# A change to a kernel

A Trainium2 kernel in raw Bass. Each change is traced through the code before it is run; then its result is given, and at the end why.

## The inputs

From the reference program:

~~~python
D_MODEL = 1024
BATCH = 1
SEQ = 256
DEPTH = 1
HG_HEADS = 4
HG_DK = 128
HG_DV = 128
HG_KEY_WIDTH = HG_HEADS * HG_DK
HG_WIDTH = HG_HEADS * HG_DV
HG_CHUNK = 64
MB_HEADS = 8
MB_DH = 64
MB_WIDTH = MB_HEADS * MB_DH
MB_BLOCK = 256
MB_TOPK = 3
MB_QCHUNK = 16
REL_BUCKETS = 32
REL_MAX_DIST = 128
N_GROUPS = 4
EXPERTS_PER_GROUP = 8
N_EXPERTS = N_GROUPS * EXPERTS_PER_GROUP
TOP_K = 2
EXPERT_HIDDEN = 512
MOE_BLOCK = 128
DN_ALPHA = (2.0 * DEPTH) ** 0.25
DN_BETA = (8.0 * DEPTH) ** -0.25
NORM_EPS = 1e-5
IN_SIZES = (HG_KEY_WIDTH, HG_KEY_WIDTH, HG_WIDTH, HG_WIDTH, MB_WIDTH, MB_WIDTH, MB_WIDTH, D_MODEL, D_MODEL)
IN_COLS = sum(IN_SIZES)
DEPTH_2 = 2
N_MIXERS = 4
N_META = 16
Q_BLOCK = 128
EPS = 1e-6
POOL_WINDOWS = (2, 4, 8, 16)
N_POOL_GROUPS = len(POOL_WINDOWS)
POOL_GROUP = D_MODEL // N_POOL_GROUPS
N_HEADS = 16
HEAD_DIM = D_MODEL // N_HEADS
MLA_HEADS = 16
MLA_Q_RANK = 384
MLA_KV_RANK = 256
MLA_NOPE = 64
MLA_ROPE = 32
MLA_V = 64
ROPE_THETA = 10000.0
def setup_inputs(seed=0):
    out = dict(first_inputs(seed))
    for name, value in second_inputs(seed + 1).items():
        if name != "x":
            out[name + "_2"] = value
    return out
def setup_inputs(seed=0):
    import zlib
    import numpy as np
    out = dict(_drawn_inputs(seed))
    spreads = {}
    factors = {'b_in': 3.787,
     'lb_logits': 5.752,
     'hg_norm_g': 3.24,
     'rel_bias': 3.893,
     'b_group': 4.096,
     'b_expert': 7.213,
     'ln2_b': 13.742,
     'norm_mix_2': 3.107,
     'norm_ffn_2': 3.443,
     'pool_scale_2': 3.699,
     'final_norm_2': 8.03}
    for name, (base, spread) in spreads.items():
        noise = np.random.default_rng([zlib.crc32(name.encode()), seed]).standard_normal(out[name].shape)
        drawn = base * np.exp(spread * noise) if base else spread * noise
        out[name] = __import__('jax').numpy.asarray(drawn.astype(out[name].dtype))
    for name, factor in factors.items():
        out[name] = (out[name] * factor).astype(out[name].dtype)
    return out
~~~

## The kernel

This version passes the check below. Parts that the changes do not touch are left out, as marked.

~~~python
import math
import numpy as np
import concourse.bass as bass
from concourse import mybir
F32 = mybir.dt.float32
F32R = mybir.dt.float32r
U32 = mybir.dt.uint32
I32 = mybir.dt.int32
ALU = mybir.AluOpType
ACT = mybir.ActivationFunctionType
AX = mybir.AxisListType.X
D = 1024
S = 256
NMETA = 16
L = S + NMETA
DFF = 2816
ALPHA = 2.0 ** 0.25
CAP = 64
KEEP = 40
NE = 32
OVR = S - KEEP
FAR = 1.0e6
BANDW = 416
POOLW = 4 * BANDW + 8 * L
HIDE = -(2.0 ** 99)
ATILES = ((0, 0, 256, 0), (128, 112, 144, 256), (256, 240, 16, 400))
AW = 416
CM = {}
# ... lines 29 to 33 left out
CMW = _at
PC = {}
# ... lines 36 to 39 left out
PCW = _at
# ... lines 41 to 43 left out
    def put(name, a):
        o, w = CM[name]
        cm[:, o:o + w] = a
# ... lines 47 to 86 left out
class Queue:
    def __init__(self, eng, sem):
        self.eng, self.sem, self.n, self.seen = eng, sem, 0, {}
    def wait(self, *tokens):
        for t in tokens:
            if t is not None and self.seen.get(t[0].name, 0) < t[1]:
                self.seen[t[0].name] = t[1]
                self.eng.wait_ge(t[0], t[1])
    def go(self, f):
        self.n += 1
        f(self.eng).then_inc(self.sem, 1)
        return self.sem, self.n
    def quiet(self, f):
        f(self.eng)
def build(nc, t, out):
    sems = []
    def sem(name):
        s = nc.alloc_semaphore(name)
        sems.append(s)
        return s
    pe, act, dve, pool, sp = (Queue(q, sem(n)) for q, n in (
        (nc.tensor, "s_pe"), (nc.scalar, "s_act"), (nc.vector, "s_dve"), (nc.gpsimd, "s_pool"), (nc.sync, "s_sp")))
    dma_count = {}
    def dma(q, dst, src, s, **kw):
        dma_count[s.name] = dma_count.get(s.name, 0) + 16
        q.quiet(lambda e: e.dma_start(dst, src, **kw).then_inc(s, 16))
        return s, dma_count[s.name]
    base = (nc.sbuf_base + 63) // 64 * 64
    KB = 1024
    def sb(name, cols, at, dt=F32, rows=128):
        return nc.alloc_sbuf_tensor_at(name, [rows, cols], dt, offset=base + at)
    def view(x, off, dims, p0=0, rows=128):
        a = x[:, :]
        w = a.ap[0][0]
        return bass.AP(tensor=a.tensor, offset=p0 * w + off, ap=[[w, rows]] + [list(v) for v in dims])
    PS = nc.alloc_psum_tensor("PS", [128, 4096], F32)
    def bank(b, off, *dims, p0=0, rows=128):
        return view(PS, 512 * b + off, dims, p0, rows)
    free = [None] * 8
    def mm(o, a, b, start, stop, last=False, **kw):
        f = lambda e: e.matmul(o, a, b, start=start, stop=stop, **kw)
        return pe.go(f) if last else pe.quiet(f)
    RN, HN = 6, 3
    raw = [sb(f"raw{i}", 2048, 8 * KB * i) for i in range(RN)]
    hi = [sb(f"hi{i}", 2048, 48 * KB + 8 * KB * i, F32R) for i in range(HN)]
    lo = [sb(f"lo{i}", 2048, 72 * KB + 8 * KB * i, F32R) for i in range(HN)]
# ... lines 133 to 136 left out
    A0 = 105 * KB
    def con(name, off=0, w=None, p0=0, rows=128):
        o, cw = CM[name]
        return view(cm, o + off, [[1, w or cw]], p0, rows)
    def par(name, i=0, w=1):
        return view(pc, PC[name][0] + i, [[1, w]])
    def warm(tok, x, off, n):
        pe.wait(tok, free[7])
        for i in range(n):
            r = mm(bank(7, 0, [1, 256]), view(x, off, [[1, 128]]), view(x, off, [[1, 256]]), True, True, last=(i == n - 1))
        free[7] = r
    units = []
    def tcols(w, rows, c0, n):
        return w[rows[0]:rows[1], c0:c0 + n].rearrange("(c p) n -> p c n", p=128)
    win = t["w_in"]
    for nm in ("f", "q", "i", "mq", "mk", "mv", "g"):
        c0 = {"q": 0, "f": 512, "i": 1024, "g": 1536, "mq": 2048, "mk": 2560, "mv": 3072}[nm]
        for j in range(2):
            units.append((nm, j, tcols(win, (0, D), c0 + 256 * j, 256), 256, 8))
    for nm, c0 in (("ga", 3584), ("gb", 4608)):
        for j in range(4):
            units.append((nm, j, tcols(win, (0, D), c0 + 256 * j, 256), 256, 8))
    for nm in ("w_proj_a", "w_proj_b"):
        for j in range(2):
            units.append((nm, j, tcols(t[nm], (0, 512), 512 * j, 512), 512, 4))
    for j in range(4):
        units.append(("w_out", j, tcols(t["w_out"], (0, D), 256 * j, 256), 256, 8))
    def gu(e):
        for j in range(4):
            units.append(("gu", (e, j), tcols(t["w_gate_up"][e], (256 * j, 256 * j + 256), 0, 1024), 1024, 2))
    def dn(e):
        for j in range(2):
            units.append(("dn", (e, j), tcols(t["w_down"][e], (256 * j, 256 * j + 256), 0, 1024), 1024, 2))
    for e in range(NE):
        gu(e)
# ... lines 172 to 174 left out
    def ffn_units(i):
        for f in range(11):
            units.append(("fg", (i, f), tcols(t["ffn_w_gate"][i], (0, D), 256 * f, 256), 256, 8))
            units.append(("fu", (i, f), tcols(t["ffn_w_up"][i], (0, D), 256 * f, 256), 256, 8))
        for c in range(4):
            for k in range(3):
                n = 8 if k < 2 else 6
                units.append(("fd", (i, c, k), tcols(t["ffn_w_down"][i], (1024 * k, 1024 * k + 128 * n), 256 * c, 256), 256, n))
    units.append(("pw", 0, t["pool_w"].rearrange("g (c p) n -> p (g c) n", p=128), 256, 8))
    ffn_units(0)
    for j in range(4):
        for i in range(3):
            units.append(("qkv", (i, j), tcols(t["sb_w_qkv"], (0, D), 1024 * i + 256 * j, 256), 256, 8))
    for j in range(4):
        units.append(("wo", j, tcols(t["sb_w_o"], (0, 768), 256 * j, 256), 256, 6))
    units.append(("wo", 4, tcols(t["sb_w_o"], (768, 1024), 0, 1024), 1024, 2))
    ffn_units(1)
    NU = len(units)
    s_raw = [sem(f"s_raw{i}") for i in range(RN)]
    loaded, hi_tok, lo_tok, used = {}, {}, {}, {}
    E0 = next(i for i, u in enumerate(units) if u[0] == "gu")
    EN = 5
    rbuf = lambda i: extra[i - E0] if E0 <= i < E0 + EN else raw[(i if i < E0 else i - EN) % RN]
    s_ex = [sem(f"s_ex{i}") for i in range(EN)]
    P0 = next(i for i, u in enumerate(units) if u[0] == "pw")
    s_g = [sem(f"s_g{i}") for i in range(4)]
    extra = {}
    def load(i):
        if i >= NU:
            return
        _, _, src, n, c = units[i]
        if i == P0:
            sp.wait((s_g[3], 16))
        prev = i - RN - EN if E0 + EN <= i < E0 + EN + RN else i - RN
        if prev >= 0:
            sp.wait(hi_tok[prev], lo_tok[prev])
        loaded[i] = dma(sp, view(rbuf(i), 0, [[n, c], [1, n]]), src, s_raw[(i if i < E0 else i - EN) % RN])
    state = {"prepped": 0, "next": 0}
    def prep():
        i = state["prepped"]
        if i >= NU:
            return
        state["prepped"] += 1
        kind, _, _, n, c = units[i]
        r, h, l = (view(x, 0, [[1, n * c]]) for x in (rbuf(i), hi[i % HN], lo[i % HN]))
        hf = view(hi[i % HN], 0, [[1, n * c]]).bitcast(F32)
        act.wait(loaded[i], used.get(i - HN))
        hi_tok[i] = act.go(lambda e: e.copy(h, r))
        q = pool if kind == "dn" and units[i][1][1] == 0 and i < P0 - 4 or i in (E0 + 1, E0 + 2, P0, P0 + 1, P0 + 2) else dve
        q.wait(loaded[i], hi_tok[i], used.get(i - HN))
        lo_tok[i] = q.go(lambda e: e.tensor_tensor(l, r, hf, ALU.subtract))
        if i < E0:
            load(i + RN if i + RN < E0 else i + RN + EN)
        elif i >= E0 + EN:
            load(i + RN)
    class Unit:
        pass
    def take(kind, tag, ahead=2):
        i = state["next"]
        state["next"] += 1
        assert units[i][0] == kind and units[i][1] == tag, (units[i][:2], kind, tag)
        while state["prepped"] <= min(i + ahead, NU - 1 if i >= P0 else P0 - 1):
            prep()
        pe.wait(hi_tok[i], lo_tok[i])
        u = Unit()
        n = units[i][3]
        u.i = i
        u.h = lambda k, c0, w: view(hi[i % HN], n * k + c0, [[1, w]])
        u.l = lambda k, c0, w: view(lo[i % HN], n * k + c0, [[1, w]])
        return u
    def release(u, tok):
        used[u.i] = tok
    def stationary_w(u, o, m, ks, xh, xl, start=True, stop=True, need=None):
        for n, k in enumerate(ks):
            if need is not None:
                pe.wait(*need[k])
            a, b = start and n == 0, stop and n == len(ks) - 1
            mm(o, u.h(n, 128 * m, 128), xh(k), a, False)
            mm(o, u.h(n, 128 * m, 128), xl(k), False, False)
            tok = mm(o, u.l(n, 128 * m, 128), xh(k), False, b, last=(n == len(ks) - 1))
        return tok
    def moving_w(u, o, c0, w, ks, xh, xl, start=True, stop=True):
        for n, k in enumerate(ks):
            a, b = start and n == 0, stop and n == len(ks) - 1
            mm(o, xh(k), u.h(n, c0, w), a, False)
            mm(o, xl(k), u.h(n, c0, w), False, False)
            tok = mm(o, xh(k), u.l(n, c0, w), False, b, last=(n == len(ks) - 1))
        return tok
    at = A0
    def area(name, cols, dt=F32, rows=128):
        nonlocal at
        x = sb(name, cols, at, dt, rows)
        at += 4 * cols
        return x
    XH, XL = area("XH", 2048, F32R), area("XL", 2048, F32R)
    QT, BT, KT, VA, GT = (area(n, 1024) for n in ("QT", "BT", "KT", "VA", "GT"))
    MQ, MK, MV = (area(n, 1024) for n in ("MQ", "MK", "MV"))
    SGA, SGB = area("SGA", 2048), area("SGB", 2048)
    D0, D1 = area("D0", 1024), area("D1", 1024)
    at -= 4096
    SL = area("SL", 1024)
    QE, KE = area("QE", 1024), area("KE", 1024)
    AA0, AA1 = area("AA0", 1024), area("AA1", 512)
    TT = [area(f"TT{i}", 512) for i in range(2)]
    PT = area("PT", 768)
# ... lines 280 to 282 left out
    SCN = sb("SCN", 1024, A0 + 4 * (2048 * 2 + 1024 * 8 + 4096 + 1024))
# ... lines 284 to 287 left out
    d_tab = nc.dram_tensor("d_tab", (8, 384), F32).ap()
    d_o = nc.dram_tensor("d_o", (NE * OVR, D), F32).ap()
    d_y = nc.dram_tensor("d_y", (NE * KEEP, D), F32).ap()
    s_x, s_c, s_p, s_r, s_scn, s_hot, s_xt = (sem(n) for n in ("s_x", "s_c", "s_p", "s_r", "s_scn", "s_hot", "s_xt"))
    s_x1 = sem("s_x1")
    tx = []
    for n in range(2):
        half = lambda x: view(x, 1024 * n, [[1, 1024]])
        tx.append(dma(act if n else sp, half(xraw), t["xT"][:, 1024 * n:1024 * n + 1024], (s_x, s_x1)[n]))
    load(0)
    load(1)
    tp = dma(act, pc[:, :], t["pc"], s_p)
    load(2)
    tscn = dma(act, SCN[:, :], t["scan"], s_scn)
    tr = dma(act, rowp[:, :], t["rows"], s_r)
    dma(act, rbs[:, :], t["rb"], s_hot)
    thot = dma(act, hot[:, :], t["hot"], s_hot)
    load(3)
    tcm = dma(act, cm[:, :], t["cm"], s_c)
    load(4)
    load(5)
    xs_ready = {}
    for n in range(2):
# ... lines 311 to 338 left out
    LB, OLB = 24, 28
# ... lines 340 to 342 left out
    def project_t(nm, j, evac):
        b = nproj[0] % 3
        nproj[0] += 1
        u = take(nm, j)
        pe.wait(free[b])
        for m in range(2):
            tok = stationary_w(u, bank(b, 256 * m, [1, 256]), m, range(8), xh, xl, need=xs_ready)
        release(u, tok)
        free[b] = evac(b, tok)
    def project_n(nm, j, row, evac):
        b = nproj[0] % 3
        nproj[0] += 1
        u = take(nm, j)
        pe.wait(free[b], txh, txl, tr, tcm)
        for i in range(2):
            o = bank(b, 256 * i, [1, 256])
            mm(o, con("ones", p0=0, rows=1), view(rowp, row + 256 * j, [[1, 256]], rows=1), True, False)
            tok = moving_w(u, o, 0, 256, range(8), xht(i), xlt(i), start=False)
        release(u, tok)
        free[b] = evac(b, tok)
    fk = {}
    def evac_f(j):
        def f(b, tok):
            act.wait(tok, tp, nb)
            for m in range(2):
                h = 2 * j + m
                act.go(lambda e: e.activation(view(BT, 256 * h, [[1, 256]]), bank(b, 256 * m, [1, 256]), ACT.Sigmoid, bias=par("b_in", 4 + h)))
                r = act.go(lambda e: e.activation(view(KT, 256 * h, [[1, 256]]), bank(b, 256 * m, [1, 256]), ACT.Sigmoid, bias=sm(32 + h), scale=-1.0))
                dve.wait(r, tlb)
                fk["k", h] = dve.go(lambda e: e.tensor_scalar(view(KT, 256 * h, [[1, 256]]), view(KT, 256 * h, [[1, 256]]), sm(OLB + h), None, ALU.mult))
                fk["f", h] = dve.go(lambda e: e.tensor_scalar(view(BT, 256 * h, [[1, 256]]), view(BT, 256 * h, [[1, 256]]), sm(OLB + h), sm(LB + h), ALU.mult, ALU.add))
            return r
        return f
    def evac_act(dst, bcol, func, key):
        def f(b, tok):
            act.wait(tok, tp)
            for m in range(2):
                r = act.go(lambda e, m=m: e.activation(dst(m), bank(b, 256 * m, [1, 256]), func, bias=par("b_in", bcol + m)))
            fk[key] = r
            return r
        return f
    def evac_tok(dst, key):
        def f(b, tok):
            dve.wait(tok)
            r = dve.go(lambda e: e.tensor_copy(dst, bank(b, 0, [256, 2], [1, 256])))
            fk[key] = r
            return r
        return f
    project_t("f", 0, evac_f(0))
    project_t("f", 1, evac_f(1))
    s_tab = sem("s_tab")
    s_tt = [sem("s_tt0"), sem("s_tt1")]
    pe.wait(thot)
    tk = mm(bank(7, 0, [1, 384], rows=8), rbs[:, :], hot[:, :], True, True, last=True)
# ... lines 397 to 399 left out
    act.wait(tk)
    ttab = dma(act, d_tab, wtab[:, :], s_tab)
    def toeplitz(pair, q):
        return dma(q, view(TT[pair % 2], 0, [[256, 2], [1, 256]]),
                   bass.AP(tensor=d_tab.tensor, offset=768 * pair, ap=[[1, 128], [384, 2], [1, 256]]), s_tt[pair % 2])
    act.wait(fk["f", 3])
# ... lines 406 to 408 left out
    DE = [D0, D1]
    LV = [128, 64, 32, 16, 8, 4, 2, 1, 0]
# ... lines 411 to 441 left out
    def level_m(n):
        m, d = LV[n], DE[n % 2]
        dve.wait(lev.get(("e", n)), fk["q", 1], fk["k", 3], fk["k", 1], lev.get("pe"), tz)
        if m == 128:
            lh = lambda x, o: view(x, o, [[256, 4], [1, 128]])
            dve.go(lambda e: e.tensor_tensor(lh(KE, 0), lh(KT, 0), lh(d, 0), ALU.mult))
            r = dve.go(lambda e: e.tensor_tensor(lh(QE, 128), lh(QT, 128), lh(d, 128), ALU.mult))
        elif m:
            half = lambda x, o: view(x, o, [[2 * m, 512 // m], [1, m]])
            dve.go(lambda e: e.tensor_tensor(half(KE, 0), half(KT, 0), half(d, 0), ALU.mult))
# ... lines 452 to 494 left out
    tt_tok = {0: toeplitz(0, pool), 1: toeplitz(1, pool)}
    for n, f in enumerate(work[1:]):
        if n < len(LV):
            level_m(n)
        f()
        if n < len(LV):
            level_s(n)
        if n + 2 < len(LV):
            level_d(n + 2)
    for h in range(4):
        dve.wait(fk["g", h // 2])
        fk["gn"] = dve.go(lambda e, h=h: e.tensor_scalar(view(GT, 256 * h, [[1, 256]]), view(GT, 256 * h, [[1, 256]]), par("hgn", h), None, ALU.mult))
    def gate(nm, j, c0, dst):
        project_t(nm, j, evac_act(lambda m: view(dst, 256 * (2 * j + m), [[1, 256]]), c0 + 2 * j, ACT.Sigmoid, (nm, j)))
    OT = sb("OT", 1024, A0 + 4 * (2048 * 2 + 1024 * 8 + 4096))
    SQ = QE
    OAH = sb("OAH", 1024, A0 + 4 * (2048 * 2), F32R)
    OAL = sb("OAL", 1024, A0 + 4 * (2048 * 2 + 1024), F32R)
    OBH = sb("OBH", 1024, A0 + 4 * (2048 * 2 + 2048), F32R)
    OBL = sb("OBL", 1024, A0 + 4 * (2048 * 2 + 3072), F32R)
# ... lines 515 to 521 left out
    to = dve.go(lambda e: e.tensor_copy(OT[:, :], bank(5, 0, [1, 1024])))
# ... lines 523 to 549 left out
    pool.wait(toh, tol)
    txt = dma(pool, view(xtok, 0, [[1024, 2], [1, 1024]]), t["x"][0].rearrange("(i p) n -> p i n", p=128), s_xt)
    gate("ga", 2, 28, SGA)
    gate("ga", 3, 28, SGA)
    moba = {"pt": [None, None], "sl": tol}
    def moba_scores(g):
        pe.wait(fk["mq", 0], fk["mq", 1], fk["mk", 0], fk["mk", 1], free[3], free[4])
        for a in range(2):
            p0 = 64 * a
            mq = lambda i: view(MQ, 256 * g + 128 * i, [[1, 128]], p0, 64)
            mm(bank(3 + a, 0, [1, 128]), mq(0), view(MK, 256 * g, [[1, 128]], p0, 64), True, True)
            r = mm(bank(3 + a, 128, [1, 256]), mq(1), view(MK, 256 * g, [[1, 256]], p0, 64), True, True, last=(a == 1))
        x = TT[g % 2]
        dve.wait(r, tt_tok[g], moba["sl"], moba["pt"][0], moba["pt"][1])
        r0 = dve.go(lambda e: e.scalar_tensor_tensor(view(SL, 0, [[384, 2], [1, 128]]), bank(3, 0, [512, 2], [1, 128]), 0.125,
                                                     view(x, 127, [[256, 2], [-1, 128]]), ALU.mult, ALU.add))
        r1 = dve.go(lambda e: e.scalar_tensor_tensor(view(SL, 128, [[384, 2], [1, 256]]), bank(3, 128, [512, 2], [1, 256]), 0.125,
                                                     view(x, 255, [[256, 2], [-1, 256]]), ALU.mult, ALU.add))
        free[3] = free[4] = r1
        if g + 2 < 4:
            pool.wait(r1)
            tt_tok[g + 2] = toeplitz(g + 2, pool)
        dve.wait(r1)
        dve.go(lambda e: e.tensor_reduce(sm(64, 2), view(SL, 0, [[384, 2], [1, 128]]), AX, ALU.max))
        r = dve.go(lambda e: e.tensor_reduce(sm(66, 2), view(SL, 128, [[384, 2], [1, 256]]), AX, ALU.max))
        dve.wait(r)
        r = dve.go(lambda e: e.tensor_scalar(sm(68, 4), sm(64, 4), -1.0, None, ALU.mult))
        act.wait(r)
        for a in range(2):
            for i in range(2):
                s = view(SL, 384 * a + 128 * i, [[1, 128 + 128 * i]])
                r = act.go(lambda e, s=s, c=68 + 2 * i + a, z=72 + 2 * i + a: e.activation(s, s, ACT.Exp, bias=sm(c), accum_out=sm(z)))
        dve.wait(r)
        r = dve.go(lambda e: e.reciprocal(sm(76, 4), sm(72, 4)))
        dve.wait(r)
        for a in range(2):
            for i in range(2):
                s = view(SL, 384 * a + 128 * i, [[1, 128 + 128 * i]])
                r = dve.go(lambda e, s=s, c=76 + 2 * i + a: e.tensor_scalar(s, s, sm(c), None, ALU.mult))
        moba["p"] = r
    def moba_out(g):
        pe.wait(moba["p"], tcm, free[5], free[6], free[7])
        tr_ = []
        for a in range(2):
            for c, s in ((0, 0), (128, 128), (256, 256)):
                r = pe.go(lambda e, c=c, s=s, a=a: e.transpose(bank(5 + a, c, [1, 128]), view(SL, 384 * a + s, [[1, 128]]), con("ident")))
            q = act if a else dve
            q.wait(r, moba.get("pv"))
            f = (lambda e, a=a: e.copy(view(PT, 384 * a, [[1, 384]]), bank(5 + a, 0, [1, 384]))) if a else \
                (lambda e, a=a: e.tensor_copy(view(PT, 384 * a, [[1, 384]]), bank(5 + a, 0, [1, 384])))
            free[5 + a] = q.go(f)
            tr_.append(free[5 + a])
            moba["pt"][a] = r
        pe.wait(*tr_)
        pe.wait(fk["mv", 0], fk["mv", 1])
        for a in range(2):
            h = 2 * g + a
            mm(bank(7, 0, [1, 256], p0=64 * a, rows=64), view(MV, 64 * h, [[1, 64]]), view(PT, 384 * a, [[1, 256]]), True, False)
            r = mm(bank(7, 128, [1, 128], p0=64 * a, rows=64), view(MV, 512 + 64 * h, [[1, 64]]), view(PT, 384 * a + 256, [[1, 128]]), False, True, last=(a == 1))
        moba["pv"] = r
        act.wait(r, tol)
        rh = act.go(lambda e: e.copy(view(OBH, 256 * g, [[1, 256]]), bank(7, 0, [1, 256])))
        dve.wait(rh)
        free[7] = dve.go(lambda e: e.tensor_tensor(view(OBL, 256 * g, [[1, 256]]), bank(7, 0, [1, 256]),
                                                   view(OBH, 256 * g, [[1, 256]]).bitcast(F32), ALU.subtract))
        moba["hl"] = (rh, free[7])
    moba_scores(0)
    for g in range(4):
        gate("gb", g, 36, SGB)
        moba_out(g)
        if g < 3:
            moba_scores(g + 1)
    def load_extra(n, off, *toks):
        extra[n] = sb(f"EX{n}", 2048, A0 + off * KB)
        _, _, src, w, c = units[E0 + n]
        sp.wait(*toks)
        loaded[E0 + n] = dma(sp, view(extra[n], 0, [[w, c], [1, w]]), src, s_ex[n])
    load_extra(0, 40, moba["hl"][1], moba["p"], moba["pv"])
    load_extra(2, 80)
    load_extra(3, 64)
    load_extra(4, 88)
    MXH = sb("MXH", 2048, A0, F32R)
    MXL = sb("MXL", 2048, A0 + 8192, F32R)
    xdone = used[state["next"] - 1]
    mix, mix_need = {}, {}
    for w, src, sg, need in (("w_proj_a", (OAH, OAL), SGA, (toh, tol)), ("w_proj_b", (OBH, OBL), SGB, moba["hl"])):
        for j in range(2):
            b = 0 if j == 0 else 2
            u = take(w, j)
            pe.wait(*need)
            pe.wait(free[b], free[b + 1])
            for m in range(4):
                tok = stationary_w(u, bank(b + m // 2, 256 * (m % 2), [1, 256]), m, range(4),
                                   lambda k: view(src[0], 256 * k, [[1, 256]]), lambda k: view(src[1], 256 * k, [[1, 256]]))
            release(u, tok)
            dve.wait(tok, fk["ga", 3], fk["gb", 3])
            for n in range(2):
                at2 = 1024 * j + 512 * n
                s = view(sg, at2, [[1, 512]])
                r = dve.go(lambda e: e.tensor_tensor(s, bank(b + n, 0, [1, 512]), s, ALU.mult))
                free[b + n] = r
                if w == "w_proj_b":
# ... lines 652 to 666 left out
    LG = sb("LG", 1024, A0 + 56 * KB)
    LBT = sb("LBT", 1024, A0 + 60 * KB)
    s_ln, s_ln2 = sem("s_ln"), sem("s_ln2")
    def bcast_row(q, dst, src, s_ln):
        return dma(q, dst[:, :], bass.AP(tensor=src.tensor, offset=src.offset, ap=[[0, 128], [1, 1024]]), s_ln)
    load_extra(1, 48, *mix_need[3], *mix_need[7])
    WR = sb("WR", 288, A0 + 29 * KB)
    s_wr = sem("s_wr")
    act.wait(*mix_need[7])
    bcast_row(act, LG, t["ln1_g"], s_ln)
    tln = bcast_row(act, LBT, t["ln1_b"], s_ln)
    twr = dma(act, WR[:, :], t["wr"], s_wr)
    wu = {}
    for j, i, ks in ((0, 0, (0, 4)), (0, 1, (0, 4)), (0, 0, (4, 8)), (0, 1, (4, 8)), (1, 0, (0, 8)), (1, 1, (0, 8)),
                     (2, 0, (0, 8)), (3, 0, (0, 8)), (2, 1, (0, 8)), (3, 1, (0, 8))):
        if j not in wu:
            wu[j] = take("w_out", j, ahead=1 if j == 3 else 2)
        b = 4 + 2 * i + j // 2
# ... lines 685 to 701 left out
    RTR = sb("RTR", 1024, A0 + 24 * KB)
    ST = sb("ST", 64, A0 + 28 * KB)
    def layer_norm(i, xin, g, b, tok, tl, reads=None):
        o = view(xin, 1024 * i, [[1, 1024]])
        st = lambda c, w: view(ST, 32 * i + c, [[1, w]])
        dve.wait(tok)
        dve.go(lambda e: e.bn_stats(st(0, 6), view(xin, 1024 * i, [[1, 512]])))
        r = dve.go(lambda e: e.bn_stats(st(6, 6), view(xin, 1024 * i + 512, [[1, 512]])))
        dve.wait(r)
        r = dve.go(lambda e: e.bn_aggr(st(12, 2), st(0, 12)))
        dve.wait(r)
        r = dve.go(lambda e: e.tensor_scalar(st(14, 1), st(13, 1), 1e-5, None, ALU.add))
        dve.wait(r)
        r = dve.go(lambda e: e.reciprocal(st(14, 1), st(14, 1)))
        act.wait(r)
        r = act.go(lambda e: e.activation(st(14, 1), st(14, 1), ACT.Sqrt))
        dve.wait(r)
        r = dve.go(lambda e: e.tensor_scalar(o, o, st(12, 1), st(14, 1), ALU.subtract, ALU.mult))
        dve.wait(r, tl)
        r = dve.go(lambda e: e.tensor_tensor(o, o, g, ALU.mult))
        q = dve if i else pool
        q.wait(r, tl)
        return q.go(lambda e: e.tensor_tensor(o, o, b[:, :], ALU.add))
    x1_tok = []
    for i in range(2):
        dve.wait(mix["o", i], txt)
        r = dve.go(lambda e, i=i: e.scalar_tensor_tensor(view(X1, 1024 * i, [[1, 1024]]), view(xtok, 1024 * i, [[1, 1024]]), ALPHA,
                                                         bank(4 + 2 * i, 0, [1, 1024]), ALU.mult, ALU.add))
        free[4 + 2 * i] = free[5 + 2 * i] = r
        x1_tok.append(layer_norm(i, X1, LG[:, :], LBT, r, tln))
        prep()
    wout_done = used[state["next"] - 1]
    X1T = sb("X1T", 2048, A0 + 32 * KB)
    LT = sb("LT", 256, A0 + 30 * KB + 256, rows=36)
    lt_tok = []
    pe.wait(twr, free[4], tr)
    for i in range(2):
        pe.wait(x1_tok[i])
        pe.wait(free[2 * i], free[2 * i + 1])
        for k in range(8):
            f = lambda e: e.transpose(bank(2 * i, 128 * k, [1, 128]), view(X1, 1024 * i + 128 * k, [[1, 128]]), con("ident"))
            r = pe.go(f) if k == 7 else pe.quiet(f)
        act.wait(r)
        free[2 * i] = free[2 * i + 1] = act.go(lambda e, i=i: e.copy(view(X1T, 128 * i, [[256, 8], [1, 128]]), bank(2 * i, 0, [128, 8], [1, 128])))
        pe.wait(free[2 * i])
        o = bank(4, 128 * i, [1, 128], rows=36)
        mm(o, view(rowp, 1024, [[1, 36]], rows=1), con("ones", rows=1), True, False)
        for k in range(8):
            r = mm(o, view(WR, 36 * k, [[1, 36]]), view(X1T, 256 * k + 128 * i, [[1, 128]]), False, k == 7, last=(k == 7))
        act.wait(r)
        lt_tok.append(act.go(lambda e: e.copy(view(LT, 128 * i, [[1, 128]], rows=36), o)))
        act.wait(wout_done)
        h, l, x = (view(y, 1024 * i, [[1, 1024]]) for y in (X1H, X1L, X1))
# ... lines 755 to 764 left out
    UI = sb("UI", 64, A0 + 28 * KB + 256, U32)
    OV, OD, OVM, MAXC = 680, 684, 688, 692
# ... lines 767 to 810 left out
    GW = 700
# ... lines 812 to 835 left out
    DP = 694
    dve.go(lambda e: e.tensor_scalar(rt(OV, [1, 4]), rt(RA, [1, 4]), float(KEEP), None, ALU.is_ge))
    r = dve.go(lambda e: e.scalar_tensor_tensor(rt(DP, [1, 4]), rt(EF, [1, 4]), float(CAP), rt(RA, [1, 4]), ALU.mult, ALU.add))
    dve.wait(r)
    tdst = dve.go(lambda e: e.scalar_tensor_tensor(rt(DST, [1, 4]), rt(OV, [1, 4]), FAR, rt(DP, [1, 4]), ALU.mult, ALU.add))
    dve.wait(tdst)
    def row_numbers():
        dve.go(lambda e: e.scalar_tensor_tensor(rt(DP, [1, 4]), rt(EF, [1, 4]), float(KEEP), rt(RA, [1, 4]), ALU.mult, ALU.add))
        dve.go(lambda e: e.tensor_scalar(rt(OVM, [1, 4]), rt(RA, [1, 4]), float(KEEP), None, ALU.is_lt))
        r = dve.go(lambda e: e.scalar_tensor_tensor(rt(OD, [1, 4]), rt(EF, [1, 4]), float(OVR), rt(RA, [1, 4]), ALU.mult, ALU.add))
        dve.wait(r)
        dve.go(lambda e: e.tensor_tensor(rt(ROW, [1, 4]), rt(DP, [1, 4]), rt(OVM, [1, 4]), ALU.mult))
        r = dve.go(lambda e: e.scalar_tensor_tensor(rt(OD, [1, 4]), rt(OD, [1, 4]), float(-KEEP), rt(OV, [1, 4]), ALU.add, ALU.mult))
        dve.wait(r)
        dve.go(lambda e: e.tensor_copy(view(UI, 32, [[1, 4]]), rt(ROW, [1, 4])))
        r = dve.go(lambda e: e.tensor_copy(view(UI, 36, [[1, 4]]), rt(OD, [1, 4])))
        dve.wait(r)
        dve.go(lambda e: e.scalar_tensor_tensor(rt(OD, [1, 4]), rt(OVM, [1, 4]), -FAR, rt(OD, [1, 4]), ALU.mult, ALU.add))
        r = dve.go(lambda e: e.tensor_reduce(rt(MAXC, [1, 1]), rt(CNT, [1, 32]), AX, ALU.max))
        dve.wait(r)
        r = dve.go(lambda e: e.tensor_scalar(rt(MAXC, [1, 1]), rt(MAXC, [1, 1]), float(KEEP), None, ALU.is_gt))
        dve.wait(r)
        return dve.go(lambda e: e.tensor_copy(view(flag, 0, [[1, 1]]), rt(MAXC, [1, 1])))
    XS = [sb(f"XS{i}", 4096, A0 + 41 * KB + 16 * KB * i, F32R) for i in range(2)]
    SS = [sb(f"SS{i}", 512, A0 + 73 * KB + 2 * KB * i, F32R) for i in range(2)]
    SF = sb("SF", 512, A0 + 29 * KB)
    DG = sb("DG", 8, A0 + 31 * KB)
    T1 = sb("T1", 1024, A0 + 77 * KB, rows=64)
    G1 = sb("G1", 1024, A0 + 81 * KB, rows=64)
    HM = sb("HM", 512, A0 + 85 * KB, rows=64)
    T2 = sb("T2", 1024, A0 + 87 * KB, rows=64)
    YY = [sb(f"YY{i}", 1024, A0 + 91 * KB + 4 * KB * i, rows=64) for i in range(2)]
    HT = [sb(f"HT{i}", 512, A0 + 32 * KB + 2 * KB * i, F32R) for i in range(2)]
    GB, DB, TB, SB_ = 0, 2, 4, (5, 6)
    xs_tok, xs_free, ss_free = {}, [None, None], [None, None]
    ex = {}
    def select(g):
        x = SS[g % 2]
        q = pool if g else dve
        q.wait(tdst, tcm, ss_free[g % 2], ex.get("dg"))
        r = q.go(lambda e: e.tensor_scalar(view(DG, 0, [[1, 4]]), rt(DST, [1, 4]), float(-256 * g), None, ALU.add))
        q.wait(r, ex.get("sf"))
        for i in range(2):
            rs = q.go(lambda e, i=i: e.tensor_scalar(view(SF, 256 * i, [[1, 256]]), con("iota"), view(DG, 2 * i, [[1, 1]]), None, ALU.is_equal))
            r2 = q.go(lambda e, i=i: e.tensor_scalar(view(x, 256 * i, [[1, 256]]), con("iota"), view(DG, 2 * i + 1, [[1, 1]]), None, ALU.is_equal))
        q.wait(r2)
        ex["dg"] = r2
        r = q.go(lambda e: e.tensor_tensor(x[:, :], x[:, :].bitcast(F32), SF[:, :], ALU.add))
        ex["sf"] = r
        ex["sel", g] = r
    def gather(g, ks):
        for k in ks:
            b = SB_[k % 2]
            pe.wait(ex["sel", g], tx1h, tx1l, free[b])
            for half, x in ((0, X1H), (1, X1L)):
                for i in range(2):
                    r = mm(bank(b, 256 * half, [1, 256]), view(x, 1024 * i + 128 * k, [[1, 128]]), view(SS[g % 2], 256 * i, [[1, 256]]),
                           i == 0, i == 1, last=(half == 1 and i == 1))
            act.wait(r, xs_free[g % 2])
            free[b] = act.go(lambda e, b=b, k=k: e.copy(view(XS[g % 2], 512 * k, [[64, 2], [128, 4], [1, 64]]), bank(b, 0, [256, 2], [64, 4], [1, 64])))
            xs_tok[g, k] = free[b]
            if k == 7:
                ss_free[g % 2] = r
                ex["last_gather"] = r
    def up(e):
        g = e // 4
        for j in range(4):
            u = take("gu", (e, j))
            if j == 0:
                pe.wait(free[GB], free[GB + 1])
            for kk in range(2):
                k = 2 * j + kk
                pe.wait(xs_tok[g, k])
                x = view(XS[g % 2], 512 * k + 128 * (e % 4), [[1, 128]])
                for c in range(2):
                    o = bank(GB + c, 0, [1, 512])
                    mm(o, x, u.h(kk, 512 * c, 512), k == 0, False)
                    tok = mm(o, x, u.l(kk, 512 * c, 512), False, k == 7, last=(kk == 1 and c == 1))
            release(u, tok)
        if e % 4 == 3:
            xs_free[g % 2] = tok
        act.wait(tok, ex.get("g1"))
        ra = act.go(lambda q: q.copy(T1[:, :], bank(GB, 0, [1, 1024], p0=64, rows=64)))
        dve.wait(ra, ex.get("hm"))
        r = dve.go(lambda q: q.tensor_tensor(G1[:, :], bank(GB, 0, [1, 1024], rows=64), T1[:, :], ALU.add))
        free[GB] = free[GB + 1] = ex["g1"] = r
    def gate_hidden(e):
        act.wait(ex["g1"])
        r = act.go(lambda q: q.activation(view(T1, 0, [[1, 512]], rows=64), view(G1, 0, [[1, 512]], rows=64), ACT.Silu))
        dve.wait(r, ex.get("tr"))
        ex["hm"] = ex["g1"] = dve.go(lambda q: q.tensor_tensor(HM[:, :], view(T1, 0, [[1, 512]], rows=64), view(G1, 512, [[1, 512]], rows=64), ALU.mult))
    def turn(e):
        pe.wait(ex["hm"], free[TB])
        for k in range(4):
            f = lambda q, k=k: q.transpose(bank(TB, 64 * k, [1, 64]), view(HM, 128 * k, [[1, 128]], rows=64), con("ident", w=64, rows=64))
            r = pe.go(f) if k == 3 else pe.quiet(f)
        ex["tr"] = r
        x = HT[e % 2]
        act.wait(r, ex.get(("down", e - 2)))
        ra = act.go(lambda q: q.copy(view(x, 0, [[128, 4], [1, 64]]), bank(TB, 0, [64, 4], [1, 64])))
        dve.wait(ra, ex.get(("down", e - 2)))
        rb = dve.go(lambda q: q.tensor_tensor(view(x, 64, [[128, 4], [1, 64]]), bank(TB, 0, [64, 4], [1, 64]), view(x, 0, [[128, 4], [1, 64]]).bitcast(F32), ALU.subtract))
        free[TB] = rb
        ex["ht", e] = (ra, rb)
    s_y = [sem("s_y0"), sem("s_y1")]
    y_tok = {}
    def down(e):
        x = HT[e % 2]
        for j in range(2):
            u = take("dn", (e, j))
            if j == 0:
                pe.wait(free[DB], free[DB + 1], *ex["ht", e])
                if e + 1 < NE:
                    gate_hidden(e + 1)
            for kk in range(2):
                k = 2 * j + kk
                for c in range(2):
                    o = bank(DB + c, 0, [1, 512])
                    s = view(x, 128 * k, [[1, 128]])
                    mm(o, s, u.h(kk, 512 * c, 512), k == 0, False)
                    tok = mm(o, s, u.l(kk, 512 * c, 512), False, k == 3, last=(kk == 1 and c == 1))
            release(u, tok)
        ex["down", e] = tok
        act.wait(tok, ex.get("t2"))
        ex["t2c"] = act.go(lambda q: q.copy(T2[:, :], bank(DB, 0, [1, 1024], p0=64, rows=64)))
    def store(e):
        dve.wait(ex["t2c"], y_tok.get(e - 2))
        y = YY[e % 2]
        r = dve.go(lambda q: q.tensor_tensor(y[:, :], bank(DB, 0, [1, 1024], rows=64), T2[:, :], ALU.add))
        free[DB] = free[DB + 1] = ex["t2"] = r
        pool.wait(r)
        y_tok[e] = dma(pool, d_y[KEEP * e:KEEP * (e + 1), :], view(y, 0, [[1, 1024]], rows=KEEP), s_y[e % 2])
    PM = sb("PM", POOLW, A0 + 41 * KB)
    LROW = sb("LROW", 2048, A0 + 65 * KB, rows=1)
    LB2 = sb("LB2", 1024, A0 + 73 * KB)
    MT = sb("MT", 1024, A0 + 81 * KB, rows=NMETA)
    s_pm, s_mt = sem("s_pm"), sem("s_mt")
    nb_ = 4 * BANDW + 4 * L
    late = (((PM, 0, 128, nb_), t["pool"]), ((PM, nb_, NMETA, 4 * L), t["pool_m"]), ((LROW, 0, 1, 1024), t["ln2_g"]),
            ((LROW, 1024, 1, 1024), t["ln2_b"]), ((MT, 0, NMETA, D), t["meta"]))
    def load_late(start, n, s_):
        (x, off, rows, w), src = late[n]
        if len(src.shape) == 1:
            src = src.rearrange("(o n) -> o n", o=1)
        return start(view(x, off, [[1, w]], rows=rows), src, s_)
    to_act = lambda dst, src, s_: dma(act, dst, src, s_)
    act.wait(*[free[4], rd])
    select(0)
# ... lines 984 to 1007 left out
    store(NE - 1)
    act.wait(ex["g1"])
    tmt = load_late(to_act, 4, s_mt)
    RR = [sb(f"RR{i}", 1024, A0 + 4 * KB * i) for i in range(4)]
    pool.wait(trow, y_tok[NE - 2], y_tok[NE - 1], ex["last_gather"], ex["t2"])
    rr_tok = []
    for n in range(4):
        pool.quiet(lambda e: e.indirect_dma_start(RR[n][:, :], None, d_y, bass.IndirectOffsetOnAxis(ap=view(UI, 32 + n, [[1, 1]]), axis=0)).then_inc(s_g[n], 16))
        rr_tok.append((s_g[n], 16))
    s_ov = [sem(f"s_ov_{n}") for n in ("pe", "act", "dve", "pool", "sp")]
    s_ore = sem("s_ore")
    s_ow, s_oy, s_og = sem("s_ow"), sem("s_oy"), [sem(f"s_og{i}") for i in range(4)]
    before = [(q.sem, q.n) for q in (pe, act, dve, pool)] + rr_tok + [tln2, tpm, tmt]
    engines = (nc.tensor, nc.scalar, nc.vector, nc.gpsimd, nc.sync)
    for q in (pe, act, dve, pool, sp):
        q.wait(trow)
    over = nc.values_load(view(flag, 0, [[1, 1]], rows=1).bitcast(I32), min_val=0, max_val=1)
    with nc.If(over > 0):
# ... lines 1026 to 1028 left out
        GUW = sb("GUW", 8192, A0 + 41 * KB)
        DNW = sb("DNW", 4096, A0 + 85 * KB)
        XG = sb("XG", 8 * OVR, A0 + 32 * KB)
        OS_ = sb("OS_", 2 * OVR, A0 + 73 * KB)
        OT_ = sb("OT_", 512, A0 + 75 * KB)
        OG = sb("OG", 512, A0 + 77 * KB)
        OY = sb("OY", 512, A0 + 29 * KB)
        OX = sb("OX", OVR, A0 + 31 * KB)
        nc.all_engine_barrier()
        with nc.Fori(0, NE) as ei:
            ope, oact, odve, opool, osp = (Queue(q, x) for q, x in zip(engines, s_ov))
            nd = [0]
            def odma(q, dst, src, s_, n):
                q.eng.dma_start(dst, src).then_inc(s_, 16)
                return s_, n
            odma(osp, view(GUW, 0, [[1024, 8], [1, 1024]]), t["w_gate_up"][bass.ds(ei, 1)].rearrange("o (c p) n -> p (o c) n", p=128), s_ow, 16)
# ... lines 1045 to 1053 left out
            def omm(o, a, b, start, stop):
                return ope.go(lambda e: e.matmul(o, a, b, start=start, stop=stop))
# ... lines 1056 to 1099 left out
        odve.wait(r)
        nc.sync.wait_ge(odve.sem, odve.n)
        for n in range(5):
            load_late(lambda dst, src, s_: nc.sync.dma_start(dst, src).then_inc(s_, 16), n, s_ore)
        nc.sync.wait_ge(s_ore, 16 * 5)
        nc.all_engine_barrier()
    AX2 = sb("AX2", 2048, A0 + 57 * KB)
    XRH = sb("XRH", 2048, A0 + 85 * KB, F32R)
    XRL = sb("XRL", 2048, A0 + 93 * KB, F32R)
    MTH = sb("MTH", 1024, A0 + 65 * KB, F32R, rows=NMETA)
    MTL = sb("MTL", 1024, A0 + 77 * KB, F32R, rows=NMETA)
    PMR = sb("PMR", POOLW, A0 + 41 * KB, F32R)
    pmr = lambda off, w, rows=128: view(PMR, off, [[1, w]], rows=rows)
    SCR = sb("SCR", 1024, A0 + 89 * KB, rows=NMETA)
    HH = sb("HH", 8 * L, A0 + 32 * KB)
    HW = 4 * 8 * L
    s_m = sem("s_m")
    act.wait(ex["down", NE - 1])
    tmeta = dma(act, view(HH, 0, [[L, 8], [1, NMETA]]), t["metaT"].rearrange("p (c n) -> p c n", c=8), s_m)
    act.wait(tx1l, xs_free[1])
    tax = act.go(lambda e: e.activation(AX2[:, :], X1[:, :], ACT.Copy, scale=ALPHA))
    act.wait(tpm)
    act.go(lambda e: e.copy(view(PMR, 0, [[1, 4 * BANDW]]), view(PM, 0, [[1, 4 * BANDW]])))
    tpmr = act.go(lambda e: e.copy(view(PMR, nb_, [[1, 4 * L]], rows=NMETA), view(PM, nb_, [[1, 4 * L]], rows=NMETA)))
    def token_rms(key, src, h, l, rows, tok, dead, scratch):
        c = 80 + 2 * key
        s1, s2 = (view(small, c + i, [[1, 1]], rows=rows) for i in range(2))
        act.wait(tok, *dead)
        r = act.go(lambda e: e.activation(scratch, src, ACT.Square, accum_out=s1))
        dve.wait(r)
        r = dve.go(lambda e: e.tensor_scalar(s2, s1, 1.0 / D, 1e-6, ALU.mult, ALU.add))
# ... lines 1131 to 1134 left out
        act.wait(r)
        rh = act.go(lambda e: e.activation(h, src, ACT.Copy, scale=s2))
        dve.wait(rh)
        return rh, dve.go(lambda e: e.scalar_tensor_tensor(l, src, s2, h.bitcast(F32), ALU.mult, ALU.subtract))
    pe.wait(tln2, *free[4:8])
    for n in range(4):
        r = mm(bank(4 + n, 0, [1, 512]), con("ones", rows=1), view(LROW, 512 * n, [[1, 512]], rows=1), True, True, last=True)
    LG2 = bank(4, 0, [1, 1024])
    act.wait(r, ex["last_gather"])
    tln2 = free[6] = free[7] = act.go(lambda e: e.copy(LB2[:, :], bank(6, 0, [1, 1024])))
    dve.wait(tln2)
    mt_tok = token_rms(2, MT[:, :], MTH[:, :], MTL[:, :], NMETA, tmt, (tln2, ex["last_gather"], ex["g1"], ex["t2"], y_tok[NE - 1], y_tok[NE - 2]), SCR[:, :])
    x2_tok, xr_tok = [], {}
    for i in range(2):
# ... lines 1149 to 1160 left out
    AH = sb("AH", 8 * L + 128, A0, F32R)
    AL = sb("AL", 8 * L + 128, A0 + 9 * KB, F32R)
    RS = sb("RS", L, A0 + 18 * KB)
    SQ1 = sb("SQ1", L, A0 + 18 * KB + 1088)
    SQS = sb("SQS", L, A0 + 18 * KB + 2176)
    PF = sb("PF", 8 * L, A0 + 22 * KB)
    AM = sb("AM", 128 + AW, A0 + 22 * KB)
    FH = sb("FH", 22 * L, A0 + 41 * KB, F32R)
    FL = sb("FL", 22 * L, A0 + 41 * KB + 88 * L, F32R)
# ... lines 1170 to 1188 left out
    for k in range(8):
        g = k // 2
        b = (4 + k) % 8
        pe.wait(free[b])
        for n, (h, l, col, off, rows) in enumerate(((XRH, XRL, 0, BANDW * g + 128, 128), (XRH, XRL, 1024, BANDW * g, 128),
                                                    (MTH, MTL, 0, nb_ + L * g, NMETA))):
            for x in (h, l):
# ... lines 1196 to 1212 left out
    class Norm:
        def __init__(self, gname, gi, afree, q0=0, half=True):
            self.g, self.gi, self.afree, self.q0, self.half = gname, gi, afree, q0, half
            self.need = {}
            self.sq = None
# ... lines 1218 to 1236 left out
        def factors(self, b):
            q0 = self.q0
            pe.wait(self.sq, free[b])
            ss["mm"] = r = mm(bank(b, 0, [1, L - q0]), con("ones"), tc(SQS, 0, q0), True, True, last=True)
            dve.wait(r)
            r = dve.go(lambda e: e.tensor_scalar(tc(RS, 0, q0), bank(b, 0, [1, L - q0]), 1.0 / D, 1e-6, ALU.mult, ALU.add))
            free[b] = r
            dve.wait(r)
            r = dve.go(lambda e: e.reciprocal(tc(RS, 0, q0), tc(RS, 0, q0)))
            act.wait(r)
            self.rs = act.go(lambda e: e.activation(tc(RS, 0, q0), tc(RS, 0, q0), ACT.Sqrt))
            return self.rs
        def columns(self, b, tiles, col):
            pe.wait(self.sq, free[b])
            for n, (p0, w) in enumerate(tiles):
                r = mm(bank(b, n, [1, 1], rows=w), view(SQS, p0, [[1, w]]), con("ones", w=1), True, True, last=True)
            ss["mm"] = r
            for n, (p0, w) in enumerate(tiles):
                v = view(small, col + n, [[1, 1]], rows=w)
                dve.wait(r)
# ... lines 1257 to 1284 left out
    def ffn(i, cur, nxt, q0, tiles=None):
        w = L - q0
        fh = {}
        for f in range(11):
            bb = 4 * (f % 2)
            for which, nm in enumerate(("fg", "fu")):
                u = take(nm, (i, f))
                for m in range(2):
# ... lines 1293 to 1296 left out
                if which == 0:
                    gtok = tok
                elif f == 0:
                    cur.factors(7)
            x = F2[f % 2]
# ... lines 1302 to 1304 left out
            flat = view(x, 0, [[1, 2 * w]])
            dve.wait(gtok, cur.rs, fh.get(f - 2))
            r = dve.go(lambda e, xa=xa, bb=bb: e.tensor_tensor(xa, pair(bb), rs, ALU.mult))
            free[bb] = free[bb + 1] = r
# ... lines 1309 to 1338 left out
        return tok
    s_am = sem("s_am")
    act.wait(*pooled[3])
    tam = dma(act, AM[:, :], t["am"], s_am)
    AMR = sb("AMR", 128 + AW, A0 + 22 * KB, F32R)
    amr = lambda off, w: view(AMR, off, [[1, w]])
# ... lines 1345 to 1350 left out
    EE = [sb(f"EE{i}", 2 * AW, A0 + 73 * KB + 8 * AW * i) for i in range(2)]
    PP = [sb(f"PP{i}", 2 * AW, A0 + 73 * KB + 8 * AW * (2 + i)) for i in range(2)]
# ... lines 1353 to 1359 left out
    PB_ = (6, 7)
    def qkv_unit(i, j):
        u = take("qkv", (i, j))
        if i < 2:
# ... lines 1364 to 1368 left out
            def evac():
                dve.wait(tok, cur.rs, pe_f)
                dst = view(Q2, 512 * j, [[S, 2], [1, w]]) if i == 0 else view(K2, 768 * j, [[384, 2], [1, w]])
                r = dve.go(lambda e: e.scalar_tensor_tensor(dst, bank(pb, 0, [512, 2], [1, w]), 0.125 if i == 0 else 1.0, view(RS, q0, [[0, 2], [1, w]]), ALU.mult, ALU.mult))
                free[pb] = free[pb + 1] = qk[i, j] = r
            if j == 0:
                first.append(evac)
            if (i, j) == (1, 0):
                cur.factors(5)
                cur.rc = cur.columns(4, ((0, 128), (128, 128), (256, 16)), 96)
                for f in first:
                    f()
            elif j:
                evac()
        else:
# ... lines 1384 to 1397 left out
    def att_scores(g):
# ... lines 1399 to 1406 left out
        E, P, z = EE[g % 2], PP[g % 2], bank(b, 0, [512, 2], [1, AW])
        act.wait(r, att.get(("pv", g - 2)), att.get(("sp", g - 2)))
        r = act.go(lambda e: e.activation(two(E), z, ACT.Abs))
        act.wait(r)
        r = act.go(lambda e: e.activation(two(E), two(E), ACT.Exp, scale=-1.0))
        act.wait(r)
        r = act.go(lambda e: e.activation(two(E), two(E), ACT.Ln, bias=1.0))
        dve.wait(r, att.get(("r", g - 2)))
        att["sp", g] = dve.go(lambda e: e.scalar_tensor_tensor(two(P), z, 0.0, two(E), ALU.max, ALU.add))
    def att_decay(g):
        b = 2 * (g % 2)
        P = PP[g % 2]
        pe.wait(att["sp", g])
        kw = dict(skip_group_check=True)
        for w in range(2):
# ... lines 1422 to 1428 left out
        att["r", g] = r
        act.wait(r, att["sp", g])
        free[b] = free[b + 1] = att["a", g] = act.go(lambda e: e.activation(two(EE[g % 2]), bank(b, 0, [512, 2], [1, AW]), ACT.Exp))
    def att_out(g):
        bo = 4 + g % 2
        A = EE[g % 2]
        pe.wait(att["a", g], qk[2, g // 2], free[bo])
        for w in range(2):
            for n, (k0, q0, wd, c) in enumerate(ATILES):
                rows = 128 if n < 2 else 16
                r = mm(bank(bo, q0, [1, wd], p0=64 * w, rows=64), view(V2, 1024 * n + 64 * (2 * g + w), [[1, 64]], rows=rows),
# ... lines 1440 to 1447 left out
    def wo_unit(j):
        u = take("wo", j)
        ks = range(6) if j < 4 else range(6, 8)
        for m in range(2 if j < 4 else 8):
# ... lines 1452 to 1454 left out
            tok = stationary_w(u, bank(b, 0, [1, S]), m, ks, lambda k: view(OH2, S * k, [[1, S]]), lambda k: view(OL2, S * k, [[1, S]]), need=o_tok)
            dve.wait(tok, att.get(("wo", k)))
            free[b] = r = att["wo", k] = dve.go(lambda e: e.tensor_tensor(tc(HH, k, NMETA), bank(b, 0, [1, S]), tc(HH, k, NMETA), ALU.add))
            if j == 4 and k:
# ... lines 1459 to 1482 left out
    FO = sb("FO", 8 * L, A0)
    pe_f = ffn(1, cur, nxt, NMETA)
    OUTB = sb("OUTB", 2048, A0 + 22 * KB)
# ... lines 1486 to 1495 left out
    for n in range(4):
# ... lines 1497 to 1500 left out
        x = q.go(f)
        sp.wait(x)
        fin.append(dma(sp, out[0, 128 * i:128 * (i + 1), 512 * c:512 * c + 512], o, s_o[n]))
    sp.wait(*fin)
    sp.wait(ttab, y_tok[NE - 1], y_tok[NE - 2])
    assert state["next"] == NU
def layout(inputs):
# ... lines 1508 to 1528 left out
def kernel(**inputs):
    import concourse.bacc as _bacc
    from concourse.bass_utils import run_bass_kernel_spmd as _run
    nc = _bacc.Bacc("TRN2", target_bir_lowering=False, num_devices=1)
    arrays, args = {}, {}
    for name, a in layout(inputs).items():
        arrays[f"in_{name}_dram"] = a
        args[name] = nc.dram_tensor(f"in_{name}_dram", a.shape, mybir.dt.from_np(a.dtype), kind="ExternalInput").ap()
    out = nc.dram_tensor("out_0_dram", (1, S, D), F32, kind="ExternalOutput").ap()
    build(nc, args, out)
    r = _run(nc, [arrays], core_ids=[0])
    return r.results[0]["out_0_dram"]
~~~

## The check

Each version is built for the chip and then run in the instruction-level simulator with its race detector on. The run must end, and the outputs must be finite and agree with the reference within bounds. A version can fail by a data race, a semaphore race, a deadlock, NaN or inf, wrong values, a read of memory that it has not written, or a refusal by the build. The simulator fills memory that was never written with NaN and refuses most reads of bytes that still belong to an earlier tile. The race detector takes semaphore waits and drains, with what follows from them, as order. Queue order serves between TensorE's matmuls and transposes, except in the row-tile case below; on another engine it does not order a compute instruction's write after an earlier compute instruction's read, whatever the distance. It also counts as data races, when nothing orders them, two engines on one PSUM bank and 32-partition quadrant, reads included; two matmuls from different row tiles of one tiling mode into one bank and quadrant; and two Pool instructions in which different Q7 cores both read or both write the same 16 partitions, the cores being counted from each operand's start partition. A wait on an engine's compute instruction covers its earlier compute instructions. Most reads of SBUF or PSUM bytes last written under another tensor's name are refused, padding included.

## Change 1, to the kernel above

~~~diff
--- before.py
+++ after.py
@@ -193,22 +193,24 @@
     s_raw = [sem(f"s_raw{i}") for i in range(RN)]
     loaded, hi_tok, lo_tok, used = {}, {}, {}, {}
     E0 = next(i for i, u in enumerate(units) if u[0] == "gu")
-    EN = 5
-    rbuf = lambda i: extra[i - E0] if E0 <= i < E0 + EN else raw[(i if i < E0 else i - EN) % RN]
-    s_ex = [sem(f"s_ex{i}") for i in range(EN)]
+    EXTRA = {E0: 0, E0 + 1: 1, E0 + 2: 2, E0 + 9: 3, E0 + 10: 4, E0 + 11: 5}
+    in_ring = [i for i in range(NU) if i not in EXTRA]
+    ring_at = {i: n for n, i in enumerate(in_ring)}
+    rbuf = lambda i: extra[EXTRA[i]] if i in EXTRA else raw[ring_at[i] % RN]
+    s_ex = [sem(f"s_ex{i}") for i in range(len(EXTRA))]
+    extra = {}
     P0 = next(i for i, u in enumerate(units) if u[0] == "pw")
     s_g = [sem(f"s_g{i}") for i in range(4)]
-    extra = {}
-    def load(i):
-        if i >= NU:
+    def load(n):
+        if n >= len(in_ring):
             return
-        _, _, src, n, c = units[i]
+        i = in_ring[n]
+        _, _, src, w, c = units[i]
+        if n >= RN:
+            sp.wait(hi_tok[in_ring[n - RN]], lo_tok[in_ring[n - RN]])
         if i == P0:
             sp.wait((s_g[3], 16))
-        prev = i - RN - EN if E0 + EN <= i < E0 + EN + RN else i - RN
-        if prev >= 0:
-            sp.wait(hi_tok[prev], lo_tok[prev])
-        loaded[i] = dma(sp, view(rbuf(i), 0, [[n, c], [1, n]]), src, s_raw[(i if i < E0 else i - EN) % RN])
+        loaded[i] = dma(sp, view(rbuf(i), 0, [[w, c], [1, w]]), src, s_raw[n % RN])
     state = {"prepped": 0, "next": 0}
     def prep():
         i = state["prepped"]
@@ -223,10 +225,8 @@
         q = pool if kind == "dn" and units[i][1][1] == 0 and i < P0 - 4 or i in (E0 + 1, E0 + 2, P0, P0 + 1, P0 + 2) else dve
         q.wait(loaded[i], hi_tok[i], used.get(i - HN))
         lo_tok[i] = q.go(lambda e: e.tensor_tensor(l, r, hf, ALU.subtract))
-        if i < E0:
-            load(i + RN if i + RN < E0 else i + RN + EN)
-        elif i >= E0 + EN:
-            load(i + RN)
+        if i in ring_at:
+            load(ring_at[i] + RN)
     class Unit:
         pass
     def take(kind, tag, ahead=2):
@@ -620,14 +620,15 @@
         if g < 3:
             moba_scores(g + 1)
     def load_extra(n, off, *toks):
+        i = next(i for i in EXTRA if EXTRA[i] == n)
         extra[n] = sb(f"EX{n}", 2048, A0 + off * KB)
-        _, _, src, w, c = units[E0 + n]
+        _, _, src, w, c = units[i]
         sp.wait(*toks)
-        loaded[E0 + n] = dma(sp, view(extra[n], 0, [[w, c], [1, w]]), src, s_ex[n])
+        loaded[i] = dma(sp, view(extra[n], 0, [[w, c], [1, w]]), src, s_ex[n])
     load_extra(0, 40, moba["hl"][1], moba["p"], moba["pv"])
     load_extra(2, 80)
     load_extra(3, 64)
-    load_extra(4, 88)
+    load_extra(5, 88)
     MXH = sb("MXH", 2048, A0, F32R)
     MXL = sb("MXL", 2048, A0 + 8192, F32R)
     xdone = used[state["next"] - 1]
@@ -730,6 +731,7 @@
         free[4 + 2 * i] = free[5 + 2 * i] = r
         x1_tok.append(layer_norm(i, X1, LG[:, :], LBT, r, tln))
         prep()
+    load_extra(4, 56, *x1_tok)
     wout_done = used[state["next"] - 1]
     X1T = sb("X1T", 2048, A0 + 32 * KB)
     LT = sb("LT", 256, A0 + 30 * KB + 256, rows=36)
~~~

### Trace

1. The diff, hunk by hunk.
   - Constants: `EN`, with five consecutive extra units, becomes the map `EXTRA = {E0:0, E0+1:1, E0+2:2, E0+9:3, E0+10:4, E0+11:5}`. `in_ring` and `ring_at` number the remaining units, `rbuf` follows them, and `s_ex` has six semaphores.
   - `load(n)` takes a ring number, waits for the unit six ring places back, and uses `s_raw[n % RN]`.
   - `prep` calls `load(ring_at[i] + RN)` for ring units only.
   - `load_extra` finds the unit through `EXTRA`. The buffer at 88 KB becomes EX5.
   - `load_extra(4, 56, *x1_tok)` is added after the layer norm loop and writes A0+56..64 KB.

2. Unit numbers. Seven names of two units give 14, the gates 8, the projections 4 and `w_out` 4, so `E0` = 30. The extras are units 30, 31, 32, 39, 40 and 41. The lines after `gu(e)` are left out, but `down(e)` calls `gate_hidden(e + 1)`, which reads the single G1 filled by `up(e + 1)`. That puts gu(0) at 30..33, gu(1) at 34..37 and dn(0) at 38, 39. Units 40 and 41 then open gu(2).

3. Ring by hand. Ring places 0..29 are units 0..29, places 30..35 are units 33..38, and place 36 is unit 42. `prep(24)` calls `load(30)`: unit 33 goes into raw[0] after `sp.wait(hi_tok[24], lo_tok[24])`, and both tokens exist. `prep(29)` loads unit 38 into raw[5]. `prep(33)` loads unit 42 into raw[0] after unit 33's tokens. Does any unit read a wrong slot? `rbuf(33)` = raw[30 % 6] = raw[0], the same slot the load used. In the middle, ring distance 6 equals unit distance 6 from unit 48 on, so P0 still waits on P0-6. At the end `n >= len(in_ring)` stops the loads. The ring closes.

4. Semaphores. Each `s_raw` slot has one load at a time, since the next load waits for both readers, which had waited for `loaded`. Each `s_ex` gets one increment of 16. Nothing here can be met by a different increment.

5. Could SP stall? Its order is ... load of unit 38, `load_extra(1)`, `load_extra(4)` with `x1_tok`, then the load of unit 42. `x1_tok` needs the `w_out` units 26..29 and `xtok`, which the Pool queue loads. No needed load stands behind the new wait, so no cycle follows. Preps before the routing: `take("w_out", 3, ahead=1)` reaches 30 and the two `prep()` calls reach 31 and 32, with EX0..EX2 all loaded earlier.

6. Is A0+56..64 KB free when EX4's load starts? LG (56..60) and LBT (60..64) lie there. Their last readers are the multiply by `g` on DVE and the add of `b` on Pool for i=0 and DVE for i=1. The Pool add waits for its multiply, and `x1_tok` holds both adds. The load is ordered after them.

7. Does EX4 stay untouched until `prep(40)`? `XS = [sb(f"XS{i}", 4096, A0 + 41 * KB + 16 * KB * i, F32R)...]`: 4096 columns are 16384 bytes, so XS0 is A0+41..57 KB. EX4 begins at 56 KB, so the two share 1024 bytes per partition, 56..57 KB. The writer is `gather(0, ...)` with `view(XS[g % 2], 512 * k, [[64, 2], [128, 4], [1, 64]])`. It covers columns 512k..512k+511. For k=7 that is bytes 14336..16383 of XS0, or A0+55..57 KB. For k=6 it is 53..55 KB, clear of EX4. So exactly the k=7 copies meet EX4.

8. When does that copy run? `up(0)` at j=3, kk=1 uses `xs_tok[0, 7]`, so gather k=7 of group 0 is written in the program before it. That step takes unit 33, and `take` there has prepped through 35. Unit 40 is prepped by `take` of unit 38 at the earliest. The order is therefore EX4 load issued, XS0 k=7 copy, then `prep(40)` reading EX4.

9. Does anything order the DMA's write before ACT's copy? The copy does `act.wait(r, xs_free[g % 2])`; `xs_free[0]` is None, and r is a PE gather matmul. PE waited for `ex["sel", 0]`, `tx1h`, `tx1l` and `free[b]`. The printed `select(0)` waits for `tdst`, `tcm` and earlier frees. The completion token `(s_ex[4], 16)` is stored only in `loaded[40]`, whose readers are the two engines in `prep(40)`. SP issues further loads, but issue is not completion; the Trainium skill's DMA page says only the full completion count shows that the data has landed. The DMA write of EX4 and the ACT write of XS0 on 56..57 KB are unordered: a write-write race.

10. Even with the DMA long finished, its last-arriving owner is lost: ACT overwrites the first 256 columns of EX4, and the hi copy of unit 40 then reads bytes last written as XS0. That refusal would come second. XS1 (57..73 KB) also covers the rest of EX4 and EX3 (64..72), but where `gather(1)` is called is in lines left out.

11. EX5 at 88..96 KB against T2 (87..91). In `down(0)`, `take` of unit 39 preps 41: ACT copies from EX5 and DVE subtracts from EX5. Then `act.wait(tok, ex.get("t2"))`, with `t2` still None, precedes the ACT write of T2. `tok` comes from PE, which waited for units 38 and 39 and `ex["ht", 0]`, not for unit 41. Is DVE's read of EX5 ordered before the T2 write? No printed wait does so. ACT's own earlier read is not ordered by queue either under the check. This is a second data race, later in the run.

12. EX2 (80..88) against T1, G1 and HM: unit 32 is taken before the end of `up(0)`, and PE waits for its hi and lo tokens before the `tok` that ACT waits on. That one closes.

13. Weighing. The earliest fault is step 9: EX4's DMA and the XS0 k=7 copy write the same 1 KB with no wait between them, on every schedule. The foreign-name read in `prep(40)` and the T2 race come after it. The forecast is a data race, with a refused stale read as the alternative form.

Verdict before the run: it fails with a data race (chance of passing: 3 in 100).

### Result

The version failed with a data race.

~~~text
RaceCondition: Single-core race (core 0)
WRITE(XS0_2674) without proper synchronization with prior op WRITE(EX4_2537) that updates s_ex4 to 16, but this WRITE only waited on s_ex4 >= 0. The prior op is SDMA packets on HWDGE queue of SP (qSPDynamicHW) engines 0,1,2,3,4,5,6,7,8,9,10,11,12,13,14,15 (#42 on engine 0).
Prior Instruction I-2540 :  SP DMACopy wait:S[s_dve]>=189 out=[dt.float32@EX4_2537_set:[[2048, 128], [1024, 2], [1, 1024]]] in=[dt.float32@in_w_gate_up_dram_set+2097152:[[1024, 128], [131072, 2], [1, 1024]]] queue=qSPDynamicHW mode=Copy oob_is_err=True cce_op=AluOpType.bypass single_packet=False ant_dge_precooked=True  update:S[s_ex4]+=16
Current Instruction I-2773 : ACT TensorCopy wait:S[s_pe]>=140 out=[dt.float32r@XS0_2674_set+3584:[[4096, 128], [64, 2], [128, 4], [1, 64]]] in=[dt.float32@PS_set+3072:[[4096, 128], [1, 512]]]  update:S[s_act]++1
~~~

## Trying a fix

Step 9 found it, on step 7's 1 KB: `s_ex4` >= 0 means XS0's k=7 copy, at column 3584, never awaited `EX4_2537`. XS starting at 40 KB ends XS0 before EX4. Step 10's XS1 and step 11's T2 overlaps need read waits.

~~~diff
--- before.py
+++ after.py
@@ -859,5 +859,5 @@
         dve.wait(r)
         return dve.go(lambda e: e.tensor_copy(view(flag, 0, [[1, 1]]), rt(MAXC, [1, 1])))
-    XS = [sb(f"XS{i}", 4096, A0 + 41 * KB + 16 * KB * i, F32R) for i in range(2)]
+    XS = [sb(f"XS{i}", 4096, A0 + 40 * KB + 16 * KB * i, F32R) for i in range(2)]
     SS = [sb(f"SS{i}", 512, A0 + 73 * KB + 2 * KB * i, F32R) for i in range(2)]
     SF = sb("SF", 512, A0 + 29 * KB)
@@ -887,4 +887,8 @@
         ex["sel", g] = r
     def gather(g, ks):
+        if g == 1:
+            while state["prepped"] <= min(E0 + 10, state["next"] + HN - 1):
+                prep()
+            act.wait(lo_tok.get(E0 + 10))
         for k in ks:
             b = SB_[k % 2]
@@ -959,5 +963,5 @@
             release(u, tok)
         ex["down", e] = tok
-        act.wait(tok, ex.get("t2"))
+        act.wait(tok, ex.get("t2"), lo_tok[E0 + 11])
         ex["t2c"] = act.go(lambda q: q.copy(T2[:, :], bank(DB, 0, [1, 1024], p0=64, rows=64)))
     def store(e):
~~~

XS0 becomes 40..56 KB and XS1 56..72 KB, so EX4 and EX3 meet XS1 alone. `gather(1)` then waits for the lo tokens of units 39 and 40, and T2, and through `t2c` also YY0, for unit 41's. The kilobyte at 40 KB was only EX0's. The main risk is a left-out call of `gather(1)` before `up(1)` ends, when unit 40 cannot yet be prepared. That seems less likely than a later call. Chance of passing: 71 in 100.

The patched version passed the check.

The pass confirms all three edits together, none tested alone; the patched version was not run on a chip. It takes XS0 off EX4's bytes and keeps all six extras. Whether the loop in `gather` prepares anything rests on a left-out call; if unit 40 had no token at that call, `lo_tok.get(E0 + 10)` would add no wait. "The kilobyte at 40 KB was only EX0's" is false: `HH`, 8704 bytes from A0+32 KB, later covers 40..40.5 KB.

## Why change 1 failed

By the check, only waits and drains, with what follows from them, order a DMA's write before another engine's; the Trainium skill's DMA page counts data as landed only at the full count. Before the change EX4 held unit 34 at 88..96 KB, clear of XS0, and PE had taken that unit before `down(0)`.

A chip is harmed too: the shared bytes hold k=7 data for experts 2 and 3, needed until after unit 40 is used, so whichever write lands last destroys data still to be read.

The trace in hindsight. The forecast was right; steps 7 to 9 decided it.

Step 5 is false in its queue order, "load of unit 38, `load_extra(1)`". Unit 25's take preps only through 27, so `prep(29)`, which loads unit 38, runs in the `w_out` takes after `load_extra(1)`. Its conclusion of no cycle is unaffected.

Step 2 inferred the unit order across left-out lines; the message's source offset 2097152, two matrices of 1024×1024, confirms that EX4 holds gu(2), j=0. Step 10 left the XS1 overlap open because the call of `gather(1)` is not printed; the patched version guards it with the wait on `lo_tok.get(E0 + 10)`. Step 11's T2 race was not run to, being later; the patched version closes it with `lo_tok[E0 + 11]`, an instruction that itself waited for `hi_tok[E0 + 11]`.

To carry over. When a prefetch buffer is placed in reused SBUF or assigned to a later unit, compare its byte span with that of every buffer that shares SBUF with it. The load must be ordered after earlier reads and writes of the shared bytes, and each later write to them must be ordered after both the load's completion and the last read of the loaded data.
